# Loading the first norm's gain vector as two column halves with separate completion semaphores

A Trainium2 kernel in raw Bass, reviewed for correctness before it was run.

## The reference

~~~python
import jax, jax.numpy as jnp
from jax import lax
import numpy as np
D_MODEL = 2048
BATCH = 1
SEQ = 512
DEPTH = 1
CHUNK = 64
Q_BLOCK = 128
N_MIXERS = 3
N_HEADS = 4
HEAD_DIM = 256
ATTN_WIDTH = N_HEADS * HEAD_DIM
DIFF_QK_DIM = HEAD_DIM // 2
D_FF = -(-8 * D_MODEL // (3 * 256)) * 256
RMS_EPS = 1e-6
DIFF_EPS = 1e-5
ALIBI_MAX_EXP = 8.0
HI = lax.Precision.HIGHEST
kernel_name = "chunk_causal_hybrid_fox_stickbreak_diffattn"
def _rmsnorm(x, g, eps=RMS_EPS):
    xf = x.astype(jnp.float32)
    y = xf * lax.rsqrt(jnp.mean(xf * xf, axis=-1, keepdims=True) + eps)
    return (y * g.astype(jnp.float32)).astype(x.dtype)
def _heads(a):
    b, s, _ = a.shape
    return a.reshape(b, s, N_HEADS, -1).transpose(0, 2, 1, 3)
def _merge_heads(o):
    b, h, s, dv = o.shape
    return o.transpose(0, 2, 1, 3).reshape(b, s, h * dv)
def _positions(t0, L):
    t = t0 + jnp.arange(Q_BLOCK, dtype=jnp.int32)
    kpos = jnp.arange(L, dtype=jnp.int32)
    return t, kpos
def _forgetting_attention(h, w_in, b_f, w_out):
    b, s, _ = h.shape
    A = ATTN_WIDTH
    proj = h @ w_in
    q = _heads(proj[..., :A]) * (HEAD_DIM ** -0.5)
    k = _heads(proj[..., A:2 * A])
    v = _heads(proj[..., 2 * A:3 * A])
    f_logit = proj[..., 3 * A:].astype(jnp.float32) + b_f.astype(jnp.float32)
    cum = jnp.cumsum(jax.nn.log_sigmoid(f_logit), axis=1).transpose(0, 2, 1)
    outs = []
    for t0 in range(0, s, Q_BLOCK):
        L = t0 + Q_BLOCK
        t, kpos = _positions(t0, L)
        logits = (jnp.einsum('bhqd,bhkd->bhqk', q[:, :, t0:L], k[:, :, :L]).astype(jnp.float32)
                  + cum[:, :, t0:L, None] - cum[:, :, None, :L])
        mask = kpos[None, :] <= t[:, None]
        p = jax.nn.softmax(jnp.where(mask, logits, -jnp.inf), axis=-1)
        outs.append(jnp.einsum('bhqk,bhkd->bhqd', p.astype(v.dtype), v[:, :, :L]))
    return _merge_heads(jnp.concatenate(outs, axis=2)) @ w_out
def _stick_breaking_attention(h, w_in, w_out):
    b, s, _ = h.shape
    A = ATTN_WIDTH
    proj = h @ w_in
    q = _heads(proj[..., :A]) * (HEAD_DIM ** -0.5)
    k = _heads(proj[..., A:2 * A])
    v = _heads(proj[..., 2 * A:])
    upper = jnp.tril(jnp.ones((Q_BLOCK, Q_BLOCK), jnp.float32), -1)
    outs = []
    for t0 in range(0, s, Q_BLOCK):
        L = t0 + Q_BLOCK
        n = L // Q_BLOCK
        t, kpos = _positions(t0, L)
        z = jnp.einsum('bhqd,bhkd->bhqk', q[:, :, t0:L], k[:, :, :L]).astype(jnp.float32)
        mask = kpos[None, :] < t[:, None]
        lom = jnp.where(mask, jax.nn.log_sigmoid(-z), 0.0)
        lom5 = lom.reshape(b, N_HEADS, Q_BLOCK, n, Q_BLOCK)
        inner = jnp.einsum('bhqnk,kj->bhqnj', lom5, upper, precision=HI)
        later = jnp.tril(jnp.ones((n, n), jnp.float32), -1)
        cross = jnp.einsum('bhqm,mn->bhqn', lom5.sum(-1), later, precision=HI)
        tail = (inner + cross[..., None]).reshape(b, N_HEADS, Q_BLOCK, L)
        a = jnp.where(mask, jnp.exp(jax.nn.log_sigmoid(z) + tail), 0.0)
        outs.append(jnp.einsum('bhqk,bhkd->bhqd', a.astype(v.dtype), v[:, :, :L]))
    return _merge_heads(jnp.concatenate(outs, axis=2)) @ w_out
def _differential_attention(h, w_in, lq1, lk1, lq2, lk2, subln, w_out, lambda_init):
    b, s, _ = h.shape
    A = ATTN_WIDTH
    f32 = jnp.float32
    proj = h @ w_in
    q = proj[..., :A].reshape(b, s, N_HEADS, 2, DIFF_QK_DIM).transpose(3, 0, 2, 1, 4) * (DIFF_QK_DIM ** -0.5)
    k = proj[..., A:2 * A].reshape(b, s, N_HEADS, 2, DIFF_QK_DIM).transpose(3, 0, 2, 1, 4)
    v = _heads(proj[..., 2 * A:])
    lam = (jnp.exp(jnp.sum(lq1.astype(f32) * lk1.astype(f32)))
           - jnp.exp(jnp.sum(lq2.astype(f32) * lk2.astype(f32))) + lambda_init)
    slopes = jnp.exp2(-ALIBI_MAX_EXP * jnp.arange(1, N_HEADS + 1, dtype=f32) / N_HEADS)
    outs = []
    for t0 in range(0, s, Q_BLOCK):
        L = t0 + Q_BLOCK
        t, kpos = _positions(t0, L)
        dist = jnp.abs(t[:, None] - kpos[None, :]).astype(f32)
        bias = -slopes[:, None, None] * dist[None]
        mask = (kpos // CHUNK)[None, :] <= (t // CHUNK)[:, None]
        def probs(qq, kk):
            logits = jnp.einsum('bhqd,bhkd->bhqk', qq[:, :, t0:L], kk[:, :, :L]).astype(f32) + bias
            return jax.nn.softmax(jnp.where(mask, logits, -jnp.inf), axis=-1)
        a = probs(q[0], k[0]) - lam * probs(q[1], k[1])
        outs.append(jnp.einsum('bhqk,bhkd->bhqd', a.astype(v.dtype), v[:, :, :L]))
    o = _rmsnorm(jnp.concatenate(outs, axis=2), subln, DIFF_EPS) * (1.0 - lambda_init)
    return _merge_heads(o) @ w_out
def _swiglu(h, w_gate_up, w_down):
    gu = h @ w_gate_up
    g, u = gu[..., :D_FF], gu[..., D_FF:]
    return (jax.nn.silu(g) * u) @ w_down
def setup_inputs(seed: int = 0) -> dict:
    key = jax.random.key(seed)
    keys = jax.random.split(key, 20)
    D, H, A = D_MODEL, N_HEADS, ATTN_WIDTH
    n_fox = len(range(0, DEPTH, N_MIXERS))
    n_sb = len(range(1, DEPTH, N_MIXERS))
    n_diff = len(range(2, DEPTH, N_MIXERS))
    def nrm(i, shape, scale):
        return jax.random.normal(keys[i], shape, jnp.float32) * scale
    return {
        "x": nrm(0, (BATCH, SEQ, D), 1.0),
        "norm_mix": 1.0 + nrm(1, (DEPTH, D), 0.02),
        "fox_w_in": nrm(2, (n_fox, D, 3 * A + H), D ** -0.5),
        "fox_b_f": 2.0 + nrm(3, (n_fox, H), 0.5),
        "fox_w_out": nrm(4, (n_fox, A, D), A ** -0.5),
        "sb_w_in": nrm(5, (n_sb, D, 3 * A), D ** -0.5),
        "sb_w_out": nrm(6, (n_sb, A, D), A ** -0.5),
        "diff_w_in": nrm(7, (n_diff, D, 3 * A), D ** -0.5),
        "diff_lambda_q1": nrm(8, (n_diff, DIFF_QK_DIM), 0.1),
        "diff_lambda_k1": nrm(9, (n_diff, DIFF_QK_DIM), 0.1),
        "diff_lambda_q2": nrm(10, (n_diff, DIFF_QK_DIM), 0.1),
        "diff_lambda_k2": nrm(11, (n_diff, DIFF_QK_DIM), 0.1),
        "diff_subln": 1.0 + nrm(12, (n_diff, HEAD_DIM), 0.02),
        "diff_w_out": nrm(13, (n_diff, A, D), A ** -0.5),
        "norm_ffn": 1.0 + nrm(14, (DEPTH, D), 0.02),
        "ffn_w_gate_up": nrm(15, (DEPTH, D, 2 * D_FF), D ** -0.5),
        "ffn_w_down": nrm(16, (DEPTH, D_FF, D), D_FF ** -0.5),
        "final_norm": 1.0 + nrm(17, (D,), 0.02),
    }
def reference(x, norm_mix, fox_w_in, fox_b_f, fox_w_out, sb_w_in, sb_w_out,
              diff_w_in, diff_lambda_q1, diff_lambda_k1, diff_lambda_q2, diff_lambda_k2,
              diff_subln, diff_w_out, norm_ffn, ffn_w_gate_up, ffn_w_down, final_norm):
    for i in range(DEPTH):
        kind, j = i % N_MIXERS, i // N_MIXERS
        h = _rmsnorm(x, norm_mix[i])
        if kind == 0:
            y = _forgetting_attention(h, fox_w_in[j], fox_b_f[j], fox_w_out[j])
        elif kind == 1:
            y = _stick_breaking_attention(h, sb_w_in[j], sb_w_out[j])
        else:
            lambda_init = 0.8 - 0.6 * float(np.exp(-0.3 * i))
            y = _differential_attention(h, diff_w_in[j], diff_lambda_q1[j], diff_lambda_k1[j],
                                        diff_lambda_q2[j], diff_lambda_k2[j], diff_subln[j],
                                        diff_w_out[j], lambda_init)
        x = x + y
        h = _rmsnorm(x, norm_ffn[i])
        x = x + _swiglu(h, ffn_w_gate_up[i], ffn_w_down[i])
    return _rmsnorm(x, final_norm)
_drawn_inputs = setup_inputs
def setup_inputs(seed=0):
    import zlib
    import numpy as np
    out = dict(_drawn_inputs(seed))
    spreads = {}
    factors = {'norm_mix': 4.331, 'norm_ffn': 4.0, 'final_norm': 2.822}
    for name, (base, spread) in spreads.items():
        noise = np.random.default_rng([zlib.crc32(name.encode()), seed]).standard_normal(out[name].shape)
        drawn = base * np.exp(spread * noise) if base else spread * noise
        out[name] = __import__('jax').numpy.asarray(drawn.astype(out[name].dtype))
    for name, factor in factors.items():
        out[name] = (out[name] * factor).astype(out[name].dtype)
    return out
~~~

## The kernel before

This version passed the check below.

Parts that the change does not touch are left out, as marked.

~~~python
from contextlib import ExitStack
import concourse.bass as bass
from concourse import mybir
F32 = mybir.dt.float32
F32R = mybir.dt.float32r
ALU = mybir.AluOpType
ACT = mybir.ActivationFunctionType
AX = mybir.AxisListType.X
P = 128
SLAB = 2048
RAW = 3
RING = 2
BANK = 512
RMS_EPS = 1e-6
FLT_MAX = 3.4028234e38
QK, VV = 4, 2
PER_HEAD = QK + VV
PASSES = ((0, 0), (0, 1), (1, 0))
class At:
    def __init__(self, off, per=0, i=0):
        assert per % (RAW * RING) == 0
        self.off, self.per, self.i = off, per, i
# ... lines 23 to 29 left out
def fox_layer(nc, x, norm_mix, w_in, b_f, w_out, norm_ffn, w_gu, w_down, norm_out, out):
    _, S, D = x.shape
    H = b_f.shape[1]
    A = w_out.shape[1]
    HD = A // H
    F = w_down.shape[1]
    NT, ND = S // P, D // P
    NH = HD // P
    NK = A // P
    NC = D // BANK
    OWN = (3, 2)
    G = 4
    GROUPS = F // P // G
    FFN = 3 * G
    SCALE = HD ** -0.5
    FIRST_WO = PER_HEAD * H
    FIRST_FFN = FIRST_WO + 2 * NC
    SLABS = FIRST_FFN + FFN * GROUPS
    TRI = NT * (NT + 1) // 2 * P
    assert S == BANK and ND * P == SLAB and NC == NT == G == 4 and NH == 2 and GROUPS * G * P == F
    assert FIRST_FFN % RING == 0 and SCALE == 2.0 ** -4
    p_at = [tb * (tb + 1) // 2 * P for tb in range(NT)]
    pt_at = {0: (0, 0), 1: (1, 0), 3: (1, 3 * P), 2: (2, 0)}
    pt_cols = [BANK, BANK, 2 * P]
    PT_BANKS = len(pt_cols)
# ... lines 55 to 60 left out
    with ExitStack() as ctx:
        def sb(name, shape, dt=F32):
            return ctx.enter_context(nc.sbuf_tensor(name, shape, dt))
        def sem(name):
            return ctx.enter_context(nc.semaphore(name))
# ... lines 66 to 73 left out
        bound = sb("bound", [P, P])
        with nc.sbuf_tensor("xres", [P, NT, D], F32) as xres, nc.sbuf_tensor("gain", [P, D], F32) as gain:
            pass
        qk = [[sb(f"{w}T_{n}", [P, NH, S], F32R) for n in ("hi", "lo")] for w in "qk"]
        v = [sb(f"v_{n}", [P, NT, HD], F32R) for n in ("hi", "lo")]
        pT = [sb(f"pT_{n}", [P, TRI], F32R) for n in ("hi", "lo")]
        vT = sb("vT", [P, NH, S])
        decay_t = sb("decay_t", [P, S], F32R)
        decay_s = sb("decay_s", [P, S], F32R)
        decay_h = sb("decay_h", [P, S], F32R)
        rows = sb("rows", [P, H, 4])
        row_of = sb("row_of", [P, 8])
        head_of = sb("head_of", [P, H])
        wf = sb("wf", [P, ND, H])
        bf_all = sb("bf_all", [P, H])
        bf = sb("bf", [P, 1])
        half = sb("half", [P, 1])
        sumsq = sb("sumsq", [P, NT, NC])
        pairs = sb("pairs", [P, 2])
        var = sb("var", [P, NT])
        rstd = sb("rstd", [P, NT])
        negmax = sb("negmax", [P, NT])
        rowsum = sb("rowsum", [P, NT])
        rinv = sb("rinv", [P, NT])
        warm = f32(decay_s[:])
        ps = ctx.enter_context(nc.psum_tensor("ps", [P, 8, BANK], F32))
        PROJ = (0, 1)
        PVB = (2, 3)
        GATE = PVB[0]
        SC = (4, 5, 6, 7)
        YB = ((0, 1, 7, 4), (2, 3, 5, 6))
        GU = ((2, 3), (0, 1))
        x_in = [sem(f"x_in{i}") for i in range(NT)]
        gain_in = sem("gain_in")
        wf_in = sem("wf_in")
        bf_in = sem("bf_in")
        raw_in = [sem(f"raw_in{i}") for i in range(RAW)]
        out_done = sem("out_done")
        hi_ready = sem("hi_ready")
        lo_ready = sem("lo_ready")
        slab_used = sem("slab_used")
        const_set = sem("const_set")
        sq_done = sem("sq_done")
        stat = sem("stat")
        var_step = sem("var_step")
        rstd_ready = sem("rstd_ready")
        h_ready = sem("h_ready")
        scaled = sem("scaled")
        h_pool = sem("h_pool")
        weighted = sem("weighted")
        out_act = sem("out_act")
        out_dve = sem("out_dve")
        h_turned = sem("h_turned")
        hT_hi = sem("hT_hi")
        hT_done = sem("hT_done")
        pad_hi = sem("pad_hi")
        pad_lo = sem("pad_lo")
        warmed = sem("warmed")
        f_done = sem("f_done")
        gate_v = sem("gate_v")
        gate_s = sem("gate_s")
        qk_hi = sem("qk_hi")
        qk_done = sem("qk_done")
        v_taken = sem("v_taken")
        decay_ready = sem("decay_ready")
        s_done = sem("s_done")
        masked = sem("masked")
        max_ready = sem("max_ready")
        exp_done = sem("exp_done")
        inv_ready = sem("inv_ready")
        p_ready = sem("p_ready")
        vt_done = sem("vt_done")
        v_hi = sem("v_hi")
        v_ready = sem("v_ready")
        pt_done = sem("pt_done")
        pt_hi = sem("pt_hi")
        pt_ready = sem("pt_ready")
        pv_done = sem("pv_done")
        o_hi = sem("o_hi")
        o_ready = sem("o_ready")
        y_done = sem("y_done")
        added = sem("added")
        silu_done = sem("silu_done")
        a_done = sem("a_done")
        a_hi = sem("a_hi")
        a_ready = sem("a_ready")
        block = ctx.enter_context(nc.Block())
        def tmp_row(tb):
            return tmp[:, :, :].rearrange("p a b -> p (a b)")[:, p_at[tb]:p_at[tb] + (tb + 1) * P]
        def pad(part):
            return oT[0][:, part * 4:(part + 1) * 4, :].rearrange("p a b -> p (a b)").rearrange(
                "p (k n) -> p k n", n=P)
        def own_chunks(norm, tb, q):
            return NT * sum(OWN[:norm]) + OWN[norm] * tb + q + 1
        def shared_chunks(norm, tb, q):
            return NT * (norm * NC - sum(OWN[:norm])) + (NC - OWN[norm]) * tb + q - OWN[norm] + 1
        def wait_normalised(eng, norm, tb, q):
            if q < OWN[norm]:
                eng.wait_ge(h_ready, own_chunks(norm, tb, q))
            else:
                eng.wait_ge(h_pool, shared_chunks(norm, tb, q))
        DOWN = [(cb, tb) for cb in range(NC) for tb in range(NT)]
        LAST_DOWN = DOWN[:NT * (NC - 2)] + [(2, 0), (2, 1), (3, 0), (3, 1), (2, 2), (3, 2), (2, 3), (3, 3)]
        def nth(cb, tb, last=True):
            return (LAST_DOWN if last else DOWN).index((cb, tb)) + 1
        def down_bank(cb, tb, last):
            return (PROJ + PVB)[tb] if last and cb == NC - 1 else SC[tb]
        def finish_before(cb, tb, finish):
            at = LAST_DOWN.index((cb, tb))
            if at and LAST_DOWN[at - 1][0] == NC - 1:
                finish(LAST_DOWN[at - 1][1])
            if at == len(LAST_DOWN) - 1:
                finish(tb)
        def squared(cb, tb):
            return NT + NT * NC + nth(cb, tb)
        def weighed(cb, tb):
            return [at for at in LAST_DOWN if at[0] < NC - 1].index((cb, tb)) + 1
        def y(tb, cb):
            return xres[:, tb, cb * BANK:(cb + 1) * BANK]
        def turned(norm, tb, q):
            if norm == 0:
                return (PROJ + PVB if tb == 1 else SC)[q], (0, 0, 1, 3)[tb] * NC + q - NC + 1 if tb > 1 else 0
            return YB[0][q], NT * NC * norm + (tb - 1) * NC + q + 1 if tb else 0
        def wait_used(eng, at):
            n = at.off
            if n < FIRST_WO:
                eng.wait_ge(slab_used, at.per * at.i + (n + 1))
            elif n < FIRST_FFN:
                cb, second = divmod(n - FIRST_WO, 2)
                if second:
                    eng.wait_ge(y_done, NT * (cb + 1))
                else:
                    eng.wait_ge(slab_used, FIRST_WO + cb + 1)
            else:
                j = n - FIRST_FFN
                if j < 2 * G:
                    eng.wait_ge(slab_used, (2 * G) * at.i + (FIRST_WO + NC + j + 1))
                else:
                    eng.wait_ge(y_done, (NT * NC) * at.i + (NT * NC + NT * (j - 2 * G + 1)))
        def slab(parts, at, part, tile, cols):
            return parts[part][:, at.ring, tile * cols:(tile + 1) * cols]
        @block.sync
        def _(sp):
            def load(at, view, source, first=False):
                if not first:
                    sp.wait_ge(lo_ready, at.count(1 - RAW))
                sp.dma_start(view, source).then_inc(raw_in[at.raw], 16)
            def tile_of(at, cols):
                return raw[:, at.raw, :].rearrange("p (k n) -> p k n", n=cols)
            def load_head(h):
                at = At(0, PER_HEAD, h)
                for j in range(PER_HEAD):
                    a = at.plus(j)
                    col = h * HD + ((j // NH) * A + (j % NH) * P)
                    load(a, tile_of(a, P), w_in_v[:, :, bass.ds(col, P)],
                         first=isinstance(h, int) and j < RAW)
            for tb in range(NT):
                sp.dma_start(xres[:, tb, :], x_v[:, tb, :]).then_inc(x_in[tb], 16)
                if tb == 0:
                    sp.dma_start(gain[:], norm_mix.rearrange("a d -> (a d)").partition_broadcast(P)
                                 ).then_inc(gain_in, 16)
                if tb == 1:
                    with nc.allow_non_contiguous_dma(reason="the gate's four columns"):
                        sp.dma_start(wf[:], w_in_v[:, :, 3 * A:3 * A + H]).then_inc(wf_in, 16)
            sp.dma_start(bf_all[:], b_f.rearrange("a h -> (a h)").partition_broadcast(P)).then_inc(bf_in, 16)
            load_head(0)
            with sp.Fori(1, H) as h:
                load_head(h)
            for j in range(2 * NC):
                a = At(FIRST_WO + j)
                cb, kt = j // 2, (j % 2) * (NK // 2)
                load(a, tile_of(a, BANK), w_out_v[:, kt:kt + NK // 2, cb * BANK:(cb + 1) * BANK])
            with sp.Fori(0, GROUPS) as g:
                at = At(FIRST_FFN, FFN, g)
                for j in range(2 * G):
                    a = at.plus(j)
                    load(a, tile_of(a, P), w_gu_v[:, :, bass.ds(g * (G * P) + ((j // 2) * P + (j % 2) * F), P)])
                for cb in range(NC):
                    a = at.plus(2 * G + cb)
                    load(a, tile_of(a, BANK), w_down_v[:, bass.ds(g * G, G), cb * BANK:(cb + 1) * BANK])
            for tb in range(NT):
                for q, ready, count in ((1, out_act, 1), (3, out_dve, 1), (0, out_dve, 2), (2, out_act, 2)):
                    sp.wait_ge(ready, 2 * tb + count)
                    sp.dma_start(out_v[:, tb, q * BANK:(q + 1) * BANK], y(tb, q)).then_inc(out_done, 16)
            sp.wait_ge(out_done, 16 * NT * NC)
        @block.gpsimd
        def _(pool):
            nc.gpsimd.memset(warm, 0.0).then_inc(const_set, 1)
            nc.gpsimd.memset(half[:], -0.5).then_inc(const_set, 1)
            nc.gpsimd.memset(ident[:], 0.0).then_inc(const_set, 1)
            nc.gpsimd.memset(bound[:], FLT_MAX).then_inc(const_set, 1)
            nc.gpsimd.memset(rows[:], 0.0).then_inc(const_set, 1)
            pool.wait_ge(const_set, 5)
            nc.gpsimd.affine_select(out=ident[:], in_=ident[:], compare_op=ALU.not_equal, fill=1.0, base=0,
                                    pattern=[[-1, P]], channel_multiplier=1).then_inc(const_set, 1)
            for part in range(2):
                nc.gpsimd.memset(oT[0][:, part * 4:(part + 1) * 4, :].bitcast(F32), 0.0).then_inc(const_set, 1)
            nc.gpsimd.affine_select(out=bound[:], in_=bound[:], compare_op=ALU.is_ge, fill=-FLT_MAX, base=0,
                                    pattern=[[-1, P]], channel_multiplier=1).then_inc(const_set, 1)
            nc.gpsimd.affine_select(out=rows[:], in_=rows[:], compare_op=ALU.not_equal, fill=1.0, base=0,
                                    pattern=[[-32, H], [-1, 4]], channel_multiplier=1).then_inc(const_set, 1)
            steps = 0
            def step(ins):
                nonlocal steps
                steps += 1
                ins.then_inc(var_step, 1)
                pool.wait_ge(var_step, steps)
            for norm in range(2):
                for tb in range(NT):
                    v1 = var[:, tb:tb + 1]
                    if norm == 0:
                        pool.wait_ge(sq_done, tb + 1)
                        total = sumsq[:, tb, 0:1]
                    else:
                        pool.wait_ge(sq_done, NT + NT * NC * norm - NT + tb + 1)
                        step(nc.gpsimd.tensor_tensor(out=pairs[:], in0=sumsq[:, tb, 0:2], in1=sumsq[:, tb, 2:4],
                                                     op=ALU.add))
                        step(nc.gpsimd.tensor_tensor(out=v1, in0=pairs[:, 0:1], in1=pairs[:, 1:2], op=ALU.add))
                        total = v1
                    step(nc.gpsimd.tensor_scalar(v1, total, 1.0 / D, RMS_EPS, ALU.mult, ALU.add))
                    nc.gpsimd.tensor_tensor(out=rstd[:, tb:tb + 1], in0=v1, in1=half[:],
                                            op=ALU.pow).then_inc(rstd_ready, 1)
                    if tb == 0:
                        pool.wait_ge(gain_in, 16 * (norm + 1))
                    for q in range(OWN[norm], NC):
                        pool.wait_ge(scaled, shared_chunks(norm, tb, q))
                        nc.gpsimd.tensor_tensor(out=tmp[:, q, :], in0=tmp[:, q, :],
                                                in1=gain[:, q * BANK:(q + 1) * BANK],
                                                op=ALU.mult).then_inc(h_pool, 1)
            pool.wait_ge(gain_in, 16 * 3)
            for cb, tb in LAST_DOWN:
                v1 = var[:, tb:tb + 1]
                pool.wait_ge(sq_done, squared(cb, tb))
                if cb < NC - 1:
                    nc.gpsimd.tensor_tensor(out=y(tb, cb), in0=y(tb, cb), in1=gain[:, cb * BANK:(cb + 1) * BANK],
                                            op=ALU.mult).then_inc(weighted, 1)
                if cb == NC - 2:
                    step(nc.gpsimd.tensor_tensor(out=v1, in0=sumsq[:, tb, 0:1], in1=sumsq[:, tb, 1:2], op=ALU.add))
                    step(nc.gpsimd.tensor_tensor(out=v1, in0=v1, in1=sumsq[:, tb, 2:3], op=ALU.add))
                    step(nc.gpsimd.tensor_scalar(v1, v1, 1.0 / D, RMS_EPS, ALU.mult, ALU.add))
                if cb == NC - 1:
                    step(nc.gpsimd.tensor_scalar(v1, sumsq[:, tb, 3:4], 1.0 / D, v1, ALU.mult, ALU.add))
                    nc.gpsimd.tensor_tensor(out=rstd[:, tb:tb + 1], in0=v1, in1=half[:],
                                            op=ALU.pow).then_inc(rstd_ready, 1)
        CONSTS = 10
        @block.scalar
        def _(act):
            def split_hi(at, first=False):
                act.wait_ge(raw_in[at.raw], at.landed())
                if not first:
                    wait_used(act, at.plus(-RING))
                nc.scalar.activation(split[0][:, at.ring, :], raw[:, at.raw, :], ACT.Copy).then_inc(hi_ready, 1)
            def take_hT(norm, tb, chunks=range(NC)):
                for q in chunks:
                    act.wait_ge(h_turned, 4 * NT * norm + 4 * tb + q + 1)
                    nc.scalar.activation(hT[0][:, 4 * q:4 * q + 4, tb * P:(tb + 1) * P],
                                         ps[:, turned(norm, tb, q)[0], :].rearrange("p (c t) -> p c t", t=P),
                                         ACT.Copy).then_inc(hT_hi, 1)
            def scale(norm, tb):
                act.wait_ge(rstd_ready, NT * norm + tb + 1)
                for q in range(OWN[norm], NC):
                    if tb:
                        act.wait_ge(h_turned, 4 * NT * norm + 4 * tb + q - 3)
# ... lines 337 to 359 left out
            def take_qk(h, at, j):
                wait_used(act, at.plus(j))
                nc.scalar.activation(qk[j // NH][0][:, j % NH, :], ps[:, PROJ[j % 2], :], ACT.Copy,
                                     scale=SCALE if j < NH else 1.0).then_inc(qk_hi, 1)
            def head(at, h, before=None):
                fresh = before is None
# ... lines 366 to 400 left out
            act.wait_ge(const_set, CONSTS)
            for r in range(4):
                nc.scalar.activation(pad(0)[:, :, r::32], wf[:], ACT.Copy).then_inc(pad_hi, 1)
            scale(0, 1)
            take_hT(0, 1)
            square_x(2)
            square_x(3)
            scale(0, 2)
            split_hi(At(0), first=True)
            take_hT(0, 2)
            scale(0, 3)
            take_hT(0, 3)
            split_hi(At(1), first=True)
            act.wait_ge(gate_v, 1)
            nc.scalar.activation(tmp[:, 1, :], tmp[:, 0, :], ACT.Abs).then_inc(gate_s, 1)
            act.wait_ge(gate_s, 1)
            nc.scalar.activation(tmp[:, 2, :], tmp[:, 1, :], ACT.Exp, scale=-1.0).then_inc(gate_s, 1)
            act.wait_ge(gate_s, 2)
            nc.scalar.activation(tmp[:, 3, :], tmp[:, 2, :], ACT.Ln, bias=1.0).then_inc(gate_s, 1)
            head(At(0, PER_HEAD, 0), 0)
            with act.Fori(1, H) as h:
                head(At(0, PER_HEAD, h), h, before=h - 1)
            wo = At(FIRST_WO)
            split_hi(wo.plus(1))
            softmax(H - 1)
            take_v(H - 1)
            take_pT(H - 1)
            take_o(H - 1)
            act.wait_ge(pv_done, NH * H)
            act.wait_ge(pt_ready, PT_BANKS * H)
            for cb in range(NC):
                act.dma_start(xres[:, :, cb * BANK:(cb + 1) * BANK],
                              x_v[:, :, cb * BANK:(cb + 1) * BANK]).then_inc(x_in[cb], 16)
            act.dma_start(gain[:], norm_ffn.rearrange("a d -> (a d)").partition_broadcast(P)).then_inc(gain_in, 16)
            def square(count, cb, tb, scratch):
                act.wait_ge(added, count)
                nc.scalar.activation(scratch, y(tb, cb),
                                     ACT.Square, accum_out=sumsq[:, tb, cb:cb + 1]).then_inc(sq_done, 1)
            split_hi(wo.plus(2))
            for cb in range(NC - 1):
                for tb in range(NT):
                    square(NT * cb + tb + 1, cb, tb, ps[:, YB[cb % 2][tb], :])
                split_hi(wo.plus(2 * cb + 3))
                if cb < NC - 2:
                    split_hi(wo.plus(2 * cb + 4))
            last = NC - 1
            for tb in range(NT):
                if tb == NT - 1:
                    split_hi(wo.plus(2 * NC))
                square(NT * last + tb + 1, last, tb, ps[:, YB[last % 2][tb], :])
                if tb == NT - 1:
                    split_hi(wo.plus(2 * NC + 1))
                    scale(1, tb)
                if tb:
                    take_hT(1, tb - 1)
                if tb < NT - 1:
                    scale(1, tb)
            take_hT(1, NT - 1)
            wait_normalised(act, 1, NT - 1, OWN[1] - 1)
            wait_normalised(act, 1, NT - 1, NC - 1)
            act.dma_start(gain[:], norm_out.partition_broadcast(P)).then_inc(gain_in, 16)
            def finish(tb):
                act.wait_ge(rstd_ready, NT * 2 + tb + 1)
                for cb in (1, 2):
                    act.wait_ge(weighted, weighed(cb, tb))
                    nc.scalar.activation(y(tb, cb), y(tb, cb), ACT.Copy,
                                         scale=rstd[:, tb:tb + 1]).then_inc(out_act, 1)
            def ffn(g, last=False):
                at = At(FIRST_FFN, FFN, g)
                for f in range(G):
                    wait_used(act, at.plus(2 * f))
                    nc.scalar.activation(tmp[:, f % 2, :], ps[:, GU[f % 2][0], :], ACT.Silu).then_inc(silu_done, 1)
                    split_hi(at.plus(2 * f + 2))
                    act.wait_ge(a_done, G * g + (f + 1))
                    nc.scalar.activation(oT[0][:, f, :], tmp[:, 2 + f % 2, :], ACT.Copy).then_inc(a_hi, 1)
                    split_hi(at.plus(2 * f + 3))
                if not last:
                    for cb in range(NC):
                        split_hi(at.plus(2 * G + 2 + cb))
                    return
                for cb, tb in LAST_DOWN:
                    if cb < NC - 2 and tb == 0:
                        split_hi(at.plus(2 * G + 2 + cb))
                    if cb:
                        act.wait_ge(sq_done, squared(cb - 1, tb))
                    square(NT * NC * GROUPS + nth(cb, tb), cb, tb, tmp[:, tb, :])
                    finish_before(cb, tb, finish)
            with act.Fori(0, GROUPS - 1) as g:
                ffn(g)
            ffn(GROUPS - 1, last=True)
        @block.vector
        def _(dve):
            def split_lo(at):
                dve.wait_ge(hi_ready, at.count(1))
                nc.vector.tensor_tensor(split[1][:, at.ring, :], raw[:, at.raw, :],
                                        f32(split[0][:, at.ring, :]), ALU.subtract).then_inc(lo_ready, 1)
            def take_hT(norm, tb):
                for q in range(4):
                    n = 4 * NT * norm + 4 * tb + q
                    dve.wait_ge(hT_hi, n + 1)
                    nc.vector.tensor_tensor(hT[1][:, 4 * q:4 * q + 4, tb * P:(tb + 1) * P],
                                            ps[:, turned(norm, tb, q)[0], :].rearrange("p (c t) -> p c t", t=P),
                                            f32(hT[0][:, 4 * q:4 * q + 4, tb * P:(tb + 1) * P]),
                                            ALU.subtract).then_inc(hT_done, 1)
            def normalise(norm, tb):
                dve.wait_ge(rstd_ready, NT * norm + tb + 1)
                if tb == 0:
                    dve.wait_ge(gain_in, 16 * (norm + 1))
                for q in range(OWN[norm]):
                    if tb:
                        dve.wait_ge(h_turned, 4 * NT * norm + 4 * tb + q - 3)
                    nc.vector.scalar_tensor_tensor(tmp[:, q, :], y(tb, q),
                                                   rstd[:, tb:tb + 1], gain[:, q * BANK:(q + 1) * BANK],
                                                   ALU.mult, ALU.mult).then_inc(h_ready, 1)
            def softmax(h):
                for tb in range(NT):
                    dve.wait_ge(s_done, NT * h + (tb + 1))
                    diag = ps[:, SC[tb], tb * P:(tb + 1) * P]
                    nc.vector.tensor_tensor(diag, diag, bound[:], ALU.min).then_inc(masked, 1)
                    dve.wait_ge(masked, NT * h + (tb + 1))
                    nc.vector.reduce_max(negmax[:, tb:tb + 1], ps[:, SC[tb], 0:(tb + 1) * P], AX,
                                         negate=True).then_inc(max_ready, 1)
                for tb in range(NT):
                    dve.wait_ge(exp_done, NT * h + (tb + 1))
                    nc.vector.reciprocal(rinv[:, tb:tb + 1], rowsum[:, tb:tb + 1]).then_inc(inv_ready, 1)
                    dve.wait_ge(inv_ready, NT * h + (tb + 1))
                    nc.vector.tensor_scalar(tmp_row(tb), tmp_row(tb), rinv[:, tb:tb + 1], None,
                                            ALU.mult).then_inc(p_ready, 1)
            def take_v(h):
                for b in range(2):
                    dve.wait_ge(v_hi, 2 * h + (b + 1))
                    nc.vector.tensor_tensor(v[1][:, 2 * b:2 * b + 2, :],
                                            ps[:, PVB[b], :].rearrange("p (t d) -> p t d", d=HD),
                                            f32(v[0][:, 2 * b:2 * b + 2, :]), ALU.subtract).then_inc(v_ready, 1)
            def take_pT(h):
                for b in range(PT_BANKS):
                    at = slice(b * BANK, b * BANK + pt_cols[b])
                    dve.wait_ge(pt_hi, PT_BANKS * h + (b + 1))
                    nc.vector.tensor_tensor(pT[1][:, at], ps[:, SC[b], 0:pt_cols[b]], f32(pT[0][:, at]),
                                            ALU.subtract).then_inc(pt_ready, 1)
            def take_o(h):
                for d in range(NH):
                    dve.wait_ge(o_hi, NH * h + (d + 1))
                    nc.vector.tensor_tensor(oT[1][:, h * NH + d, :], ps[:, PVB[d], :],
                                            f32(oT[0][:, h * NH + d, :]), ALU.subtract).then_inc(o_ready, 1)
            def take_qk(h, j):
                dve.wait_ge(qk_hi, QK * h + (j + 1))
                hi, lo = (part[:, j % NH, :] for part in qk[j // NH])
                nc.vector.scalar_tensor_tensor(lo, ps[:, PROJ[j % 2], :], SCALE if j < NH else 1.0, f32(hi),
                                               ALU.mult, ALU.subtract).then_inc(qk_done, 1)
            def head(at, h, head_col, before=None):
# ... lines 552 to 625 left out
            split_lo(wo.plus(1))
            softmax(H - 1)
            take_v(H - 1)
            take_pT(H - 1)
            take_o(H - 1)
            def add(count, cb, bank, tb):
                dve.wait_ge(y_done, count)
                part = y(tb, cb)
                nc.vector.tensor_tensor(part, ps[:, bank, :], part, ALU.add).then_inc(added, 1)
            split_lo(wo.plus(2))
            for cb in range(NC - 1):
                dve.wait_ge(x_in[cb], 32)
                for tb in range(NT):
                    add(NT * cb + tb + 1, cb, YB[cb % 2][tb], tb)
                split_lo(wo.plus(2 * cb + 3))
                if cb < NC - 2:
                    split_lo(wo.plus(2 * cb + 4))
            cb = NC - 1
            dve.wait_ge(x_in[cb], 32)
            for tb in range(NT):
                if tb == NT - 1:
                    split_lo(wo.plus(2 * NC))
                add(NT * cb + tb + 1, cb, YB[cb % 2][tb], tb)
                if tb == NT - 1:
                    normalise(1, tb)
                    split_lo(wo.plus(2 * NC + 1))
                if tb:
                    take_hT(1, tb - 1)
                if tb < NT - 1:
                    normalise(1, tb)
            take_hT(1, NT - 1)
            def finish(tb):
                dve.wait_ge(rstd_ready, NT * 2 + tb + 1)
                dve.wait_ge(gain_in, 16 * 3)
                nc.vector.scalar_tensor_tensor(y(tb, NC - 1), y(tb, NC - 1), rstd[:, tb:tb + 1],
                                               gain[:, (NC - 1) * BANK:NC * BANK],
                                               ALU.mult, ALU.mult).then_inc(out_dve, 1)
                dve.wait_ge(weighted, tb + 1)
                nc.vector.tensor_scalar(y(tb, 0), y(tb, 0), rstd[:, tb:tb + 1], None,
                                        ALU.mult).then_inc(out_dve, 1)
            def ffn(g, last=False):
                at = At(FIRST_FFN, FFN, g)
                for f in range(G):
                    split_lo(at.plus(2 * f + 2))
                    dve.wait_ge(silu_done, G * g + (f + 1))
                    wait_used(dve, at.plus(2 * f + 1))
                    a = tmp[:, 2 + f % 2, :]
                    nc.vector.tensor_tensor(a, ps[:, GU[f % 2][1], :], tmp[:, f % 2, :],
                                            ALU.mult).then_inc(a_done, 1)
                    dve.wait_ge(a_hi, G * g + (f + 1))
                    nc.vector.tensor_tensor(oT[1][:, f, :], a, f32(oT[0][:, f, :]),
                                            ALU.subtract).then_inc(a_ready, 1)
                    split_lo(at.plus(2 * f + 3))
                for cb, tb in LAST_DOWN if last else DOWN:
                    add((NT * NC) * g + (NT * NC + nth(cb, tb, last)), cb, down_bank(cb, tb, last), tb)
                    if last:
                        finish_before(cb, tb, finish)
                    if tb == NT - 1 and not (last and cb >= NC - 2):
                        split_lo(at.plus(2 * G + 2 + cb))
            with dve.Fori(0, GROUPS - 1) as g:
                ffn(g)
            ffn(GROUPS - 1, last=True)
        @block.tensor
        def _(pe):
            def products(bank, stationary, moving, tiles, first=True, last=True):
                for t in tiles:
                    for sp, mp in PASSES:
                        ins = nc.tensor.matmul(bank, stationary(sp, t), moving(mp, t),
                                               start=first and t == tiles[0] and (sp, mp) == PASSES[0],
                                               stop=last and t == tiles[-1] and (sp, mp) == PASSES[-1])
                return ins
            def turn(norm, tb):
# ... lines 698 to 706 left out
            ALL = slice(0, S)
            EARLY, LATE = slice(0, S // 2), slice(S // 2, S)
# ... lines 709 to 713 left out
            def scores(h):
                pe.wait_ge(decay_ready, h + 1)
                pe.wait_ge(qk_done, QK * h + QK)
                for tb in range(NT):
                    t, keys = slice(tb * P, (tb + 1) * P), (tb + 1) * P
                    bank = ps[:, SC[tb], 0:keys]
                    products(bank, lambda part, d: qk[0][part][:, d, t], lambda part, d: qk[1][part][:, d, 0:keys],
# ... lines 721 to 824 left out
            def half(cb, part, tb):
                pe.wait_ge(lo_ready, wo.plus(2 * cb + part).count(1))
                if part == 0 and cb >= 2:
                    pe.wait_ge(sq_done, NT + NT * (cb - 2) + tb + 1)
                ins = mix(cb, tb, range(4 * part, 4 * part + 4), first=part == 0, last=part == 1)
# ... lines 830 to 837 left out
            for tb, part in ((0, 0), (1, 0), (0, 1), (1, 1), (2, 0), (2, 1), (3, 0), (3, 1)):
                if part == 1 and tb == 2:
                    turn(1, 0)
                half(NC - 1, part, tb)
                if part == 1 and tb == 2:
                    turn(1, 1)
            turn(1, 2)
            def ffn(g, first=False, last=False):
                at = At(FIRST_FFN, FFN, g)
                if first:
# ... lines 848 to 854 left out
                    project(at.plus(1), 3, LATE).then_inc(slab_used, 1)
                for f in range(1 if first else 0, G):
                    if f >= 2:
                        pe.wait_ge(a_ready, G * g + (f - 1))
# ... lines 859 to 864 left out
                def bank_free(cb, tb):
                    before = NT * NC + nth(cb - 1, tb, last) if cb else nth(NC - 1, tb, last=False)
                    pe.wait_ge(added, (NT * NC) * g + before)
                pe.wait_ge(a_ready, G * g + (G - 1))
# ... lines 869 to 873 left out
                for tb in range(2):
                    down(0, tb, [G - 1], start=False).then_inc(y_done, 1)
                for cb, tb in (LAST_DOWN if last else DOWN)[2:]:
                    pe.wait_ge(lo_ready, at.plus(2 * G + cb).count(1))
                    if not (last and cb == NC - 1):
                        bank_free(cb, tb)
                    down(cb, tb, range(G)).then_inc(y_done, 1)
# ... lines 881 to 884 left out
_INS = ["x", "norm_mix", "fox_w_in", "fox_b_f", "fox_w_out", "norm_ffn", "ffn_w_gate_up", "ffn_w_down", "final_norm"]
def kernel(**inputs):
# ... lines 887 to 892 left out
    for name in _INS:
        a = _np.ascontiguousarray(inputs[name])
        arrays[f"in_{name}_dram"] = a
        args.append(nc.dram_tensor(f"in_{name}_dram", a.shape, _mybir.dt.from_np(a.dtype), kind="ExternalInput").ap())
    shape = tuple(inputs["x"].shape)
    args.append(nc.dram_tensor("out_0_dram", shape, _mybir.dt.float32, kind="ExternalOutput").ap())
# ... lines 899 to 902 left out
~~~

## The change

The first RMSNorm needs its gain vector broadcast to all 128 partitions, and that load sits between the first blocks of `x` on the sync queue. The change loads it as two halves of 1024 columns, one after block 0 of `x` and one after block 1, so that block 1 arrives sooner and the first chunks can be normalised once their own half has landed. Each half has its own semaphore in `gain_in`, and a helper `wait_gains` picks the one that covers a chunk. The two later gain loads stay whole and continue counting on `gain_in[0]`.

~~~diff
--- before.py
+++ after.py
@@ -103,9 +103,9 @@
         SC = (4, 5, 6, 7)
         YB = ((0, 1, 7, 4), (2, 3, 5, 6))
         GU = ((2, 3), (0, 1))
         x_in = [sem(f"x_in{i}") for i in range(NT)]
-        gain_in = sem("gain_in")
+        gain_in = [sem(f"gain_in{i}") for i in range(2)]
         wf_in = sem("wf_in")
         bf_in = sem("bf_in")
         raw_in = [sem(f"raw_in{i}") for i in range(RAW)]
         out_done = sem("out_done")
@@ -166,8 +166,10 @@
         def own_chunks(norm, tb, q):
             return NT * sum(OWN[:norm]) + OWN[norm] * tb + q + 1
         def shared_chunks(norm, tb, q):
             return NT * (norm * NC - sum(OWN[:norm])) + (NC - OWN[norm]) * tb + q - OWN[norm] + 1
+        def wait_gains(eng, norm, q):
+            eng.wait_ge(gain_in[1 if norm == 0 and q >= NC // 2 else 0], 16 * (norm + 1))
         def wait_normalised(eng, norm, tb, q):
             if q < OWN[norm]:
                 eng.wait_ge(h_ready, own_chunks(norm, tb, q))
             else:
@@ -228,11 +230,12 @@
                     load(a, tile_of(a, P), w_in_v[:, :, bass.ds(col, P)],
                          first=isinstance(h, int) and j < RAW)
             for tb in range(NT):
                 sp.dma_start(xres[:, tb, :], x_v[:, tb, :]).then_inc(x_in[tb], 16)
-                if tb == 0:
-                    sp.dma_start(gain[:], norm_mix.rearrange("a d -> (a d)").partition_broadcast(P)
-                                 ).then_inc(gain_in, 16)
+                if tb < 2:
+                    cols = slice(tb * (D // 2), (tb + 1) * (D // 2))
+                    sp.dma_start(gain[:, cols], norm_mix[:, cols].rearrange("a d -> (a d)").partition_broadcast(P)
+                                 ).then_inc(gain_in[tb], 16)
                 if tb == 1:
                     with nc.allow_non_contiguous_dma(reason="the gate's four columns"):
                         sp.dma_start(wf[:], w_in_v[:, :, 3 * A:3 * A + H]).then_inc(wf_in, 16)
             sp.dma_start(bf_all[:], b_f.rearrange("a h -> (a h)").partition_broadcast(P)).then_inc(bf_in, 16)
@@ -293,15 +296,15 @@
                     step(nc.gpsimd.tensor_scalar(v1, total, 1.0 / D, RMS_EPS, ALU.mult, ALU.add))
                     nc.gpsimd.tensor_tensor(out=rstd[:, tb:tb + 1], in0=v1, in1=half[:],
                                             op=ALU.pow).then_inc(rstd_ready, 1)
                     if tb == 0:
-                        pool.wait_ge(gain_in, 16 * (norm + 1))
+                        wait_gains(pool, norm, NC - 1)
                     for q in range(OWN[norm], NC):
                         pool.wait_ge(scaled, shared_chunks(norm, tb, q))
                         nc.gpsimd.tensor_tensor(out=tmp[:, q, :], in0=tmp[:, q, :],
                                                 in1=gain[:, q * BANK:(q + 1) * BANK],
                                                 op=ALU.mult).then_inc(h_pool, 1)
-            pool.wait_ge(gain_in, 16 * 3)
+            wait_gains(pool, 2, 0)
             for cb, tb in LAST_DOWN:
                 v1 = var[:, tb:tb + 1]
                 pool.wait_ge(sq_done, squared(cb, tb))
                 if cb < NC - 1:
@@ -430,9 +433,9 @@
             act.wait_ge(pt_ready, PT_BANKS * H)
             for cb in range(NC):
                 act.dma_start(xres[:, :, cb * BANK:(cb + 1) * BANK],
                               x_v[:, :, cb * BANK:(cb + 1) * BANK]).then_inc(x_in[cb], 16)
-            act.dma_start(gain[:], norm_ffn.rearrange("a d -> (a d)").partition_broadcast(P)).then_inc(gain_in, 16)
+            act.dma_start(gain[:], norm_ffn.rearrange("a d -> (a d)").partition_broadcast(P)).then_inc(gain_in[0], 16)
             def square(count, cb, tb, scratch):
                 act.wait_ge(added, count)
                 nc.scalar.activation(scratch, y(tb, cb),
                                      ACT.Square, accum_out=sumsq[:, tb, cb:cb + 1]).then_inc(sq_done, 1)
@@ -457,9 +460,9 @@
                     scale(1, tb)
             take_hT(1, NT - 1)
             wait_normalised(act, 1, NT - 1, OWN[1] - 1)
             wait_normalised(act, 1, NT - 1, NC - 1)
-            act.dma_start(gain[:], norm_out.partition_broadcast(P)).then_inc(gain_in, 16)
+            act.dma_start(gain[:], norm_out.partition_broadcast(P)).then_inc(gain_in[0], 16)
             def finish(tb):
                 act.wait_ge(rstd_ready, NT * 2 + tb + 1)
                 for cb in (1, 2):
                     act.wait_ge(weighted, weighed(cb, tb))
@@ -503,11 +506,11 @@
                                             f32(hT[0][:, 4 * q:4 * q + 4, tb * P:(tb + 1) * P]),
                                             ALU.subtract).then_inc(hT_done, 1)
             def normalise(norm, tb):
                 dve.wait_ge(rstd_ready, NT * norm + tb + 1)
-                if tb == 0:
-                    dve.wait_ge(gain_in, 16 * (norm + 1))
                 for q in range(OWN[norm]):
+                    if tb == 0:
+                        wait_gains(dve, norm, q)
                     if tb:
                         dve.wait_ge(h_turned, 4 * NT * norm + 4 * tb + q - 3)
                     nc.vector.scalar_tensor_tensor(tmp[:, q, :], y(tb, q),
                                                    rstd[:, tb:tb + 1], gain[:, q * BANK:(q + 1) * BANK],
@@ -655,9 +658,9 @@
                     normalise(1, tb)
             take_hT(1, NT - 1)
             def finish(tb):
                 dve.wait_ge(rstd_ready, NT * 2 + tb + 1)
-                dve.wait_ge(gain_in, 16 * 3)
+                wait_gains(dve, 2, 0)
                 nc.vector.scalar_tensor_tensor(y(tb, NC - 1), y(tb, NC - 1), rstd[:, tb:tb + 1],
                                                gain[:, (NC - 1) * BANK:NC * BANK],
                                                ALU.mult, ALU.mult).then_inc(out_dve, 1)
                 dve.wait_ge(weighted, tb + 1)
~~~

## The check

The check is the build for the chip, then a run in the instruction-level simulator with its race detector on. The run must end, and the outputs must be finite and agree with the reference within bounds. The ways it can end:

A. it passes
B. a data race: two accesses to the same memory (SBUF, PSUM or DRAM) that nothing orders, a PSUM bank conflict among them
C. a semaphore race: a wait that different increments can meet, or an increment or clear that is not ordered with a wait and can change what the wait sees
D. deadlock or hang: instructions wait on each other for ever, whether the build finds the cycle, the simulator stops, or the run times out
E. NaN or inf turns up in an output or on the way
F. wrong values: finite, but they differ from the reference by more than the check allows
G. a read of memory that was never written or still holds another tile's data, or an access out of bounds
H. the build refuses the kernel: no space, an operand or instruction that the hardware rules do not allow, or a check of the builder such as low-precision accumulation
I. the chip stops the program with an error

## The review, before the run

**Columns against semaphores.** `cols = slice(tb * (D // 2), (tb + 1) * (D // 2))` gives columns 0–1023 on `gain_in[0]` and 1024–2047 on `gain_in[1]`. A chunk is 512 columns, so q=0,1 lie in the first half and q=2,3 in the second. `q >= NC // 2` with NC=4 selects exactly that. No chunk straddles the cut.

**Readers in norm 0.** OWN[0] is 3. VectorE reads q=0,1,2 and now waits per chunk: `gain_in[0]`≥16 twice, then `gain_in[1]`≥16. GpSimd reads only q=3 and waits `wait_gains(pool, norm, NC - 1)`, which is `gain_in[1]`≥16. It no longer waits for half 0, but it reads none of it. Later row blocks follow on the same engines after these waits. ScalarE's shared-chunk scaling leaves the gain to GpSimd.

**Counts.** `gain_in[0]` receives 16 from SP, 16 from ACT's `norm_ffn` load and 16 from ACT's `norm_out` load. The waits are 16, 32 and 48. `gain_in[1]` receives 16 once and is waited on only at 16, because the helper uses it only for norm 0. All visible uses of `gain_in` are converted, and no list reaches `wait_ge`.

**Mixed increments.** The Trainium skill's DMA page warns that two transfers in flight on one semaphore can satisfy a wait with partial completions. SP's half-0 load and ACT's `norm_ffn` load share `gain_in[0]`. ACT issues the latter only after `pv_done` and `pt_ready` for every head. Those depend on projections of the complete hT, hence on `h_ready` chunks produced after VectorE's wait for 16. The third load follows both `wait_normalised(act, 1, NT - 1, ...)` waits, so VectorE and GpSimd have already passed 32. At most one transfer per semaphore is in flight.

**Shared memory.** `xres` and `gain` are allocated and released before qk, v, pT, vT and the decay tiles, so they overlap. Relative to the start, xres takes 0–32 KiB and gain 32–40 KiB. The later tiles are qk 0–16, v 16–24, pT 24–34, vT 34–38, decay_t 38–40 and decay_s 40–42. Half 1, at 36–40, lies under vT's second half and decay_t, and its load is now issued later. Both tiles are produced from the complete hT. VectorE's q=2 and GpSimd's q=3 chunks, which enter hT, wait for `gain_in[1]`, so the chain through the transposes orders the load before those writes. The early memset of `warm` hits decay_s, just outside gain.

**Overwriting gain.** ACT's `norm_ffn` load follows both halves and all norm-0 reads through the same chain. The `norm_out` load follows all norm-1 reads as before.

**Deadlock.** SP issues both halves without any wait, so VectorE's stop inside the first `normalise` cannot form a cycle.

**Later norms.** In norm 1 both engines wait for `gain_in[0]`≥32, which covers the whole 2048-column load. VectorE's q=0 and q=1 waits there are redundant and harmless. In the final norm, `wait_gains(pool, 2, 0)` and the same call in VectorE's `finish` give 48.

**Build and numerics.** One more semaphore stays within the 256 on the core, of which some are reserved. The destination is 128 partitions by 4 KiB contiguous, fp32 on both sides. Arithmetic is unchanged.

**Least trusted.** The expression `norm_mix[:, cols].rearrange("a d -> (a d)")` merges a leading dimension of size 1 and step 2048 with a run of 1024. A view builder that insists on matching steps even for a size-1 dimension would refuse it. The old code merged a full row, where the steps agreed. A size-1 dimension is never stepped, so the merge is well defined; acceptance by the builder is likely, though no quoted line proves it. This is the only suspicion left open.

A 0.85, B 0.03, C 0.03, D 0.01, E 0.005, F 0.01, G 0.01, H 0.05, I 0.005

Forecast: A.

## The result

The version passed the check.

## An earlier try

An earlier version of this change failed with a semaphore race:

~~~text
SemaphoreRace: DVE (I-1019) waits for semaphore $104 gain_in >= 16, which can be met by SP (I-53) (incremented it to 16) and also by SP (I-55) (incremented it to 32): on hardware the wait may pass after either.
~~~

From that version to this one:

~~~diff
--- before.py
+++ after.py
@@ -98,19 +98,19 @@
         warm = f32(decay_s[:])
         ps = ctx.enter_context(nc.psum_tensor("ps", [P, 8, BANK], F32))
         PROJ = (0, 1)
         PVB = (2, 3)
         GATE = PVB[0]
         SC = (4, 5, 6, 7)
         YB = ((0, 1, 7, 4), (2, 3, 5, 6))
         GU = ((2, 3), (0, 1))
         x_in = [sem(f"x_in{i}") for i in range(NT)]
-        gain_in = sem("gain_in")
+        gain_in = [sem(f"gain_in{i}") for i in range(2)]
         wf_in = sem("wf_in")
         bf_in = sem("bf_in")
         raw_in = [sem(f"raw_in{i}") for i in range(RAW)]
         out_done = sem("out_done")
         hi_ready = sem("hi_ready")
         lo_ready = sem("lo_ready")
         slab_used = sem("slab_used")
         const_set = sem("const_set")
         sq_done = sem("sq_done")
@@ -161,20 +161,20 @@
         def tmp_row(tb):
             return tmp[:, :, :].rearrange("p a b -> p (a b)")[:, p_at[tb]:p_at[tb] + (tb + 1) * P]
         def pad(part):
             return oT[0][:, part * 4:(part + 1) * 4, :].rearrange("p a b -> p (a b)").rearrange(
                 "p (k n) -> p k n", n=P)
         def own_chunks(norm, tb, q):
             return NT * sum(OWN[:norm]) + OWN[norm] * tb + q + 1
         def shared_chunks(norm, tb, q):
             return NT * (norm * NC - sum(OWN[:norm])) + (NC - OWN[norm]) * tb + q - OWN[norm] + 1
-        def gains(norm, q):
-            return 16 * (norm + 2) if norm or q >= NC // 2 else 16
+        def wait_gains(eng, norm, q):
+            eng.wait_ge(gain_in[1 if norm == 0 and q >= NC // 2 else 0], 16 * (norm + 1))
         def wait_normalised(eng, norm, tb, q):
             if q < OWN[norm]:
                 eng.wait_ge(h_ready, own_chunks(norm, tb, q))
             else:
                 eng.wait_ge(h_pool, shared_chunks(norm, tb, q))
         DOWN = [(cb, tb) for cb in range(NC) for tb in range(NT)]
         LAST_DOWN = DOWN[:NT * (NC - 2)] + [(2, 0), (2, 1), (3, 0), (3, 1), (2, 2), (3, 2), (2, 3), (3, 3)]
         def nth(cb, tb, last=True):
             return (LAST_DOWN if last else DOWN).index((cb, tb)) + 1
@@ -228,19 +228,19 @@
                     a = at.plus(j)
                     col = h * HD + ((j // NH) * A + (j % NH) * P)
                     load(a, tile_of(a, P), w_in_v[:, :, bass.ds(col, P)],
                          first=isinstance(h, int) and j < RAW)
             for tb in range(NT):
                 sp.dma_start(xres[:, tb, :], x_v[:, tb, :]).then_inc(x_in[tb], 16)
                 if tb < 2:
                     cols = slice(tb * (D // 2), (tb + 1) * (D // 2))
                     sp.dma_start(gain[:, cols], norm_mix[:, cols].rearrange("a d -> (a d)").partition_broadcast(P)
-                                 ).then_inc(gain_in, 16)
+                                 ).then_inc(gain_in[tb], 16)
                 if tb == 1:
                     with nc.allow_non_contiguous_dma(reason="the gate's four columns"):
                         sp.dma_start(wf[:], w_in_v[:, :, 3 * A:3 * A + H]).then_inc(wf_in, 16)
             sp.dma_start(bf_all[:], b_f.rearrange("a h -> (a h)").partition_broadcast(P)).then_inc(bf_in, 16)
             load_head(0)
             with sp.Fori(1, H) as h:
                 load_head(h)
             for j in range(2 * NC):
                 a = At(FIRST_WO + j)
@@ -291,25 +291,25 @@
                         pool.wait_ge(sq_done, NT + NT * NC * norm - NT + tb + 1)
                         step(nc.gpsimd.tensor_tensor(out=pairs[:], in0=sumsq[:, tb, 0:2], in1=sumsq[:, tb, 2:4],
                                                      op=ALU.add))
                         step(nc.gpsimd.tensor_tensor(out=v1, in0=pairs[:, 0:1], in1=pairs[:, 1:2], op=ALU.add))
                         total = v1
                     step(nc.gpsimd.tensor_scalar(v1, total, 1.0 / D, RMS_EPS, ALU.mult, ALU.add))
                     nc.gpsimd.tensor_tensor(out=rstd[:, tb:tb + 1], in0=v1, in1=half[:],
                                             op=ALU.pow).then_inc(rstd_ready, 1)
                     if tb == 0:
-                        pool.wait_ge(gain_in, gains(norm, NC - 1))
+                        wait_gains(pool, norm, NC - 1)
                     for q in range(OWN[norm], NC):
                         pool.wait_ge(scaled, shared_chunks(norm, tb, q))
                         nc.gpsimd.tensor_tensor(out=tmp[:, q, :], in0=tmp[:, q, :],
                                                 in1=gain[:, q * BANK:(q + 1) * BANK],
                                                 op=ALU.mult).then_inc(h_pool, 1)
-            pool.wait_ge(gain_in, gains(2, NC - 1))
+            wait_gains(pool, 2, 0)
             for cb, tb in LAST_DOWN:
                 v1 = var[:, tb:tb + 1]
                 pool.wait_ge(sq_done, squared(cb, tb))
                 if cb < NC - 1:
                     nc.gpsimd.tensor_tensor(out=y(tb, cb), in0=y(tb, cb), in1=gain[:, cb * BANK:(cb + 1) * BANK],
                                             op=ALU.mult).then_inc(weighted, 1)
                 if cb == NC - 2:
                     step(nc.gpsimd.tensor_tensor(out=v1, in0=sumsq[:, tb, 0:1], in1=sumsq[:, tb, 1:2], op=ALU.add))
                     step(nc.gpsimd.tensor_tensor(out=v1, in0=v1, in1=sumsq[:, tb, 2:3], op=ALU.add))
@@ -428,19 +428,19 @@
             softmax(H - 1)
             take_v(H - 1)
             take_pT(H - 1)
             take_o(H - 1)
             act.wait_ge(pv_done, NH * H)
             act.wait_ge(pt_ready, PT_BANKS * H)
             for cb in range(NC):
                 act.dma_start(xres[:, :, cb * BANK:(cb + 1) * BANK],
                               x_v[:, :, cb * BANK:(cb + 1) * BANK]).then_inc(x_in[cb], 16)
-            act.dma_start(gain[:], norm_ffn.rearrange("a d -> (a d)").partition_broadcast(P)).then_inc(gain_in, 16)
+            act.dma_start(gain[:], norm_ffn.rearrange("a d -> (a d)").partition_broadcast(P)).then_inc(gain_in[0], 16)
             def square(count, cb, tb, scratch):
                 act.wait_ge(added, count)
                 nc.scalar.activation(scratch, y(tb, cb),
                                      ACT.Square, accum_out=sumsq[:, tb, cb:cb + 1]).then_inc(sq_done, 1)
             split_hi(wo.plus(2))
             for cb in range(NC - 1):
                 for tb in range(NT):
                     square(NT * cb + tb + 1, cb, tb, ps[:, YB[cb % 2][tb], :])
                 split_hi(wo.plus(2 * cb + 3))
@@ -455,19 +455,19 @@
                     split_hi(wo.plus(2 * NC + 1))
                     scale(1, tb)
                 if tb:
                     take_hT(1, tb - 1)
                 if tb < NT - 1:
                     scale(1, tb)
             take_hT(1, NT - 1)
             wait_normalised(act, 1, NT - 1, OWN[1] - 1)
             wait_normalised(act, 1, NT - 1, NC - 1)
-            act.dma_start(gain[:], norm_out.partition_broadcast(P)).then_inc(gain_in, 16)
+            act.dma_start(gain[:], norm_out.partition_broadcast(P)).then_inc(gain_in[0], 16)
             def finish(tb):
                 act.wait_ge(rstd_ready, NT * 2 + tb + 1)
                 for cb in (1, 2):
                     act.wait_ge(weighted, weighed(cb, tb))
                     nc.scalar.activation(y(tb, cb), y(tb, cb), ACT.Copy,
                                          scale=rstd[:, tb:tb + 1]).then_inc(out_act, 1)
             def ffn(g, last=False):
                 at = At(FIRST_FFN, FFN, g)
                 for f in range(G):
@@ -503,19 +503,19 @@
                     dve.wait_ge(hT_hi, n + 1)
                     nc.vector.tensor_tensor(hT[1][:, 4 * q:4 * q + 4, tb * P:(tb + 1) * P],
                                             ps[:, turned(norm, tb, q)[0], :].rearrange("p (c t) -> p c t", t=P),
                                             f32(hT[0][:, 4 * q:4 * q + 4, tb * P:(tb + 1) * P]),
                                             ALU.subtract).then_inc(hT_done, 1)
             def normalise(norm, tb):
                 dve.wait_ge(rstd_ready, NT * norm + tb + 1)
                 for q in range(OWN[norm]):
                     if tb == 0:
-                        dve.wait_ge(gain_in, gains(norm, q))
+                        wait_gains(dve, norm, q)
                     if tb:
                         dve.wait_ge(h_turned, 4 * NT * norm + 4 * tb + q - 3)
                     nc.vector.scalar_tensor_tensor(tmp[:, q, :], y(tb, q),
                                                    rstd[:, tb:tb + 1], gain[:, q * BANK:(q + 1) * BANK],
                                                    ALU.mult, ALU.mult).then_inc(h_ready, 1)
             def softmax(h):
                 for tb in range(NT):
                     dve.wait_ge(s_done, NT * h + (tb + 1))
                     diag = ps[:, SC[tb], tb * P:(tb + 1) * P]
@@ -653,19 +653,19 @@
                     normalise(1, tb)
                     split_lo(wo.plus(2 * NC + 1))
                 if tb:
                     take_hT(1, tb - 1)
                 if tb < NT - 1:
                     normalise(1, tb)
             take_hT(1, NT - 1)
             def finish(tb):
                 dve.wait_ge(rstd_ready, NT * 2 + tb + 1)
-                dve.wait_ge(gain_in, gains(2, NC - 1))
+                wait_gains(dve, 2, 0)
                 nc.vector.scalar_tensor_tensor(y(tb, NC - 1), y(tb, NC - 1), rstd[:, tb:tb + 1],
                                                gain[:, (NC - 1) * BANK:NC * BANK],
                                                ALU.mult, ALU.mult).then_inc(out_dve, 1)
                 dve.wait_ge(weighted, tb + 1)
                 nc.vector.tensor_scalar(y(tb, 0), y(tb, 0), rstd[:, tb:tb + 1], None,
                                         ALU.mult).then_inc(out_dve, 1)
             def ffn(g, last=False):
                 at = At(FIRST_FFN, FFN, g)
                 for f in range(G):
~~~

## Why

The risky place is the wait for the first half of the gain while the second half is still loading. SP issues both halves without a wait between them. The earlier try put both on one semaphore and let `gains(norm, q)` return 16 for q=0 and q=1. The detector refused that wait: `gain_in >= 16` "can be met by SP (I-53) (incremented it to 16) and also by SP (I-55) (incremented it to 32)".

On the chip this is more than formal. By the Trainium skill's page "DMA: Bandwidth & Descriptors", a transfer's 16 comes from engines that finish independently. Two transfers in flight on one semaphore can therefore reach 16 together before the first has fully landed.

The version that passed differs from that try only in the semaphores and the counts that follow from them. `.then_inc(gain_in[tb], 16)` gives each half its own counter. `gain_in[1]` receives 16 once in the whole kernel and is only ever waited on at 16. The two runs together pin the cause.

`gain_in[0]` still serves three loads, at 16, 32 and 48. They never overlap.

- **The second load against the wait for 16.** ACT issues the `norm_ffn` load after `act.wait_ge(pt_ready, PT_BANKS * H)`, a count of 12. VectorE raises `pt_ready` itself, in `take_pT`. The last raise comes from `take_pT(H - 1)`, after everything VectorE does for norm 0, including its waits for 16. So the counter has stood at 16, and been seen there, before the next transfer starts.
- **The third load against the waits for 32.** ACT issues `norm_out` after two `wait_normalised` calls. They ask for `h_ready` of 4·3 + 2·3 + 1 + 1 = 20 and `h_pool` of 4 + 2·3 + 3 − 2 + 1 = 12. Those are the totals of both norms: 12 + 8 and 4 + 8. VectorE and GpSimd have passed their waits for 32 and finished reading the gain by then. The same counts order the overwrite of `gain`.

The choice of counter is right for every reader. In norm 0 `OWN` is 3: VectorE takes q=0 and q=1 from half 0 and q=2 from half 1, and GpSimd takes q=3 from half 1. GpSimd's call `wait_gains(pool, norm, NC - 1)` therefore needs only `gain_in[1]`. Chunks are 512 columns and the cut is at 1024, so no chunk straddles it.

The condition `norm == 0 and` matters. Without it, GpSimd's call in norm 1, also with q=3, would wait for 32 on a counter that ends at 16 and never continue (not run). Had VectorE waited once per row block with q=0 instead of once per chunk, nothing in its printed code would have awaited half 1 before q=2 of block 0 (not run).

`gain` shares its bytes with later tiles. Counted from the start of `xres`, half 1 lies at 36 to 40 KiB, under the second half of `vT` and `decay_t`. Both are made from projections of the full `hT`, which needs the q=2 and q=3 chunks. Those chunks waited for `gain_in[1]`, so the later issue of half 1 does no harm.

The view `norm_mix[:, cols].rearrange("a d -> (a d)")` was accepted. The earlier try already got through the build with it, since its failure came from the detector naming two SP increments.

The evidence does not settle whether the split saves time; no timing is shown. Some links of the norm-0 chain, such as the calls of `normalise(0, tb)` and the writes of `vT` and `decay_t`, lie in lines left out; the passing run supports them.

## On a chip

The pass does not show that the split shortens the start on a chip: the skill's DMA page gives each transfer a fixed cost of about 2 µs and runs all transfers on the same 16 engines, so the gain must be measured. The ordering itself should carry over, because each wait on the gain asks for the whole count (16, 32 or 48) of the loads issued so far on its semaphore, with at most one of them in flight; this rests on the code and that page.

## The review in hindsight

The forecast was right. The deciding step was the paragraph on mixed increments, which asked whether two loads could be in flight on one counter and closed with "At most one transfer per semaphore is in flight." The earlier try failed at precisely that point, so the review tested the right property. Its chain through `hT` holds as far as the printed lines and the passing run show. A shorter one was in plain view: the last `pt_ready` increments come from VectorE's own `take_pT(H - 1)`.

There is one real flaw. "VectorE's q=0 and q=1 waits there are redundant and harmless" is too strong. In norm 1 the q=0 wait is what orders VectorE behind ACT's `norm_ffn` load; only the q=1 wait repeats it. The `rstd_ready` wait does not stand in for it, since GpSimd raises `rstd_ready` for block 0 before it waits for the gain.

The suspicion about merging the size-1 dimension was fairly left open with a small chance. The earlier try shows that the builder accepted the view.

## What to carry to other kernels

When one DMA is split so that consumers can start on the first part, give each part that may be in flight at the same time its own semaphore; issuing the parts in order on one queue does not make a lower count mean that the first part has landed. Before a semaphore is used again for a later load, where some wait asks for the earlier load's count alone and not for the total, check that the earlier load has landed before the later one is issued, and, if both write the same buffer, that its readers have finished. Then recount each wait against the increments of the counter that it now names.
